# A change to a kernel

A Trainium2 kernel in raw Bass. Each change is traced through the code before it is run; then its result is given, and at the end why.

## The inputs

From the reference program:

~~~python
D_MODEL = 1024
BATCH = 1
SEQ = 256
DEPTH = 1
A_HEADS = 8
A_KV_HEADS = 2
A_HEAD_DIM = 64
IDX_HEADS = 8
IDX_DIM = 64
TOPK_MAX = 256
B_HEADS = 8
B_HEAD_DIM = 64
A_WIDTH = A_HEADS * A_HEAD_DIM
B_WIDTH = B_HEADS * B_HEAD_DIM
MIX_WIDTH = A_WIDTH + B_WIDTH
A_KV_WIDTH = A_KV_HEADS * A_HEAD_DIM
IDX_Q_WIDTH = IDX_HEADS * IDX_DIM
IN_SPLITS = (A_WIDTH, A_KV_WIDTH, A_KV_WIDTH, IDX_Q_WIDTH, IDX_DIM, IDX_HEADS,
             B_WIDTH, B_WIDTH, B_WIDTH, B_HEADS)
IN_COLS = sum(IN_SPLITS)
Q_BLOCK = 128
N_GROUPS = 4
EXPERTS_PER_GROUP = 8
N_EXPERTS = N_GROUPS * EXPERTS_PER_GROUP
TOPK_EXPERT = 2
D_FF_EXPERT = D_MODEL // 4
N_MOD = 6
EPS = 1e-6
HG_HEADS = 4
HG_KDIM = 128
HG_VDIM = 128
HG_WIDTH = HG_HEADS * HG_KDIM
CHUNK = 32
LRU_WIDTH = 512
LRU_BLOCKS = 8
LRU_BLOCK_DIM = LRU_WIDTH // LRU_BLOCKS
CONV_WIDTH = 4
LRU_C = 8.0
D_MIX = HG_WIDTH + LRU_WIDTH
D_IN = 4 * HG_WIDTH + 2 * LRU_WIDTH
D_FF = -(-8 * D_MODEL // (3 * 256)) * 256
def setup_inputs(seed=0):
    out = dict(first_inputs(seed))
    for name, value in second_inputs(seed + 1).items():
        if name != "x":
            out[name + "_2"] = value
    return out
def setup_inputs(seed=0):
    import zlib
    import numpy as np
    out = dict(_drawn_inputs(seed))
    spreads = {}
    factors = {'g_mix': 2.753,
     'g_out_a': 8.0,
     'g_out_b': 8.0,
     'g_ffn': 7.174,
     'b_group': 8.0,
     'b_router': 8.0,
     'g_final': 15.637,
     'mix_norm_w_2': 3.579,
     'hg_norm_w_2': 24.143,
     'lru_ba_2': 55.975,
     'lru_bx_2': 40.81,
     'ffn_norm_w_2': 13.013,
     'final_norm_w_2': 7.468,
     'conv_b_2': 5.985}
    for name, (base, spread) in spreads.items():
        noise = np.random.default_rng([zlib.crc32(name.encode()), seed]).standard_normal(out[name].shape)
        drawn = base * np.exp(spread * noise) if base else spread * noise
        out[name] = __import__('jax').numpy.asarray(drawn.astype(out[name].dtype))
    for name, factor in factors.items():
        out[name] = (out[name] * factor).astype(out[name].dtype)
    return out
~~~

## The kernel

This version passes the check below. Parts that the changes do not touch are left out, as marked.

~~~python
from contextlib import ExitStack
import concourse.bass as bass
from concourse import mybir
F32 = mybir.dt.float32
I32 = mybir.dt.int32
U32 = mybir.dt.uint32
ALU = mybir.AluOpType
ACT = mybir.ActivationFunctionType
AX = mybir.AxisListType
ENG = mybir.EngineType
P = 128
L = 256
BLK = L // P
D = 1024
KT = D // P
# ... lines 16 to 23 left out
EXPERTS = GROUPS * PER_GROUP
FE = 256
PAIRS = 2 * L
WIN = 64
WINDOWS = PAIRS // WIN
TEAMS = EXPERTS // 2
COLS = PAIRS + WIN
# ... lines 31 to 51 left out
FFN_N = -(-FT // FFN_STEP)
DOWN_STEP = 6
DOWN_N = -(-FT // DOWN_STEP)
HOMES = SLOTS + 2
LATE = ([("expert", e, 4 if e % HOMES == HOMES - 1 else 2) for e in range(EXPERTS)]
        + [("in2", c, 2) for c in range(4)]
        + [("out2", c, 1) for c in range(2)] + [("ffn", c, 2) for c in range(FFN_N)]
        + [("down", c, 1) for c in range(DOWN_N)])
NUMBER = {(kind, c): n for n, (kind, c, _) in enumerate(LATE)}
ADA0_OWN = ("scale 0", "scale 3", "scale 5", "scale 7", "shift 5")
XT_BANK = (2, 3, 1, 5)
STD = {"tok": 1, "b": 2, "a": 3, 3: 4, 2: 5, 4: 6, 6: 7}
SSQ = {"b": 1, "a": 2, 3: 3, 2: 4, 4: 5, 6: 6}
SUMS = {"b": 1, "a": 2, "g": 3, "x": 4, "ffn": 5, "out": 6}
SIGMOID = {"f": 1, "q": 2, "gelu": 3, "g": 4}
FOR_ACT = {"last_diff": 1, "half_power": 2, "gelu_in": 3}
SQUARED = {2: 0, 4: 2, 6: 4}
SCALED = {3: 0, 2: KT, 4: 2 * KT, 5: 3 * KT}
GROUP_COLS = 8
FIRST_TILES = 6
ROUTE_COLS = GROUP_COLS + EXPERTS
ORDER = ([("ada0", 0, 3, 0), ("ada0", 3, 2, 1), ("ada0", 7, 1, 2), ("in", 0, 1, 3), ("ada", 0, 1, 0), ("in", 1, 1, 1), ("in", 2, 2, 2), ("ada", 1, 1, 0), ("in", 3, 2, 3),
          ("ada", 2, 1, 1), ("ada", 3, 1, 0), ("in", 4, 1, 2), ("ada", 4, 1, 1), ("ada", 5, 1, 0),
          ("out", 0, 1, 1), ("out", 1, 1, 3)]
         + [(kind, c, dmas, n % HOMES if kind == "expert" else (n + 2) % SLOTS) for n, (kind, c, dmas) in enumerate(LATE)])
SLOT, ARRIVED = {}, {}
_counts = [0] * HOMES
for _kind, _c, _dmas, _slot in ORDER:
# ... lines 80 to 86 stand in the diff
for _rows, _list in ((PA_ROWS, [("c", 8), ("b_ada", 48), ("g_mix", 8), ("g_ffn", 8), ("g_final", 8)]),
                     (PB_ROWS, [("g_out_a", 4), ("g_out_b", 4), ("mix2", 8), ("ffn2", 8), ("final2", 8),
                                ("lb0", 4), ("lb1", 4), ("hg_norm", 1), ("conv_w", 16), ("conv_b", 4),
                                ("lru_ba", 4), ("lru_bx", 4), ("lru_a", 4)])):
    _at = 0
    for _name, _k in _list:
        _rows[_name] = (_at, _at + _k)
        _at += _k
PA_N = 80
N_CONST, N_PAR_A, N_PAR, N_WR = 11, 5, 16, 5
PB_N = 73
class Count:
    def __init__(self):
        self.n = 0
    def up(self, k=1):
        self.n += k
        return self.n
def build(nc, x, c, w_ada, b_ada, g_mix, w_in, b_forget, g_out_a, g_out_b, w_out, g_ffn, w_group,
          b_group, w_router, b_router, w_gate, w_up, w_down, g_final, mix_norm_w_2, w_in_2, hg_lb_2,
          hg_norm_w_2, conv_w_2, conv_b_2, lru_wa_2, lru_ba_2, lru_wx_2, lru_bx_2, lru_a_2, w_out_2,
          ffn_norm_w_2, w_gate_up_2, w_down_2, final_norm_w_2, out):
    with ExitStack() as ctx:
        def sb(name, shape, dt=F32):
            return ctx.enter_context(nc.sbuf_tensor(name, shape, dt))
        def sem(name):
            return ctx.enter_context(nc.semaphore(name))
        ring = sb("ring", [P, SLOTS, SLOT_F])
        xT = sb("xT", [P, KT, L])
        hs = sb("hs", [P, 2, KT, L])
        hT, sq = hs[:, 0], hs[:, 1]
        mixT = sb("mixT", [P, KT, L])
        tok = sb("tok", [P, BLK, D])
        ident = sb("ident", [P, P])
# ... lines 120 to 129 left out
        wins_i = sb("wins_i", [1, WINDOWS, TEAMS], I32)
# ... lines 131 to 175 left out
        xw = cut(4608, 2 * KT, WIN).rearrange("p (u k) n -> p u k n", u=2)
# ... lines 177 to 183 left out
        put = cut(8192, 2 * BLK, 2, WIN).rearrange("p (u b) h r -> p u b h r", u=2)
        put_two = cut(14240, BLK, 2, WIN)
        own_rows = sb("own_rows", [P, WINDOWS, TEAMS])[:]
        turned = cut(10240, 2, 512)
        put_both = cut(8192, 2 * BLK, 3, WIN).rearrange("p (u b) h r -> p u b h r", u=2)
        act_turned = cut(10240, 2, FE)
        put_turned = ((cut(10752, L), cut(11008, L)), (cut(8960, L), cut(13312, L)))
        y_low = (cut(9216, 512), rstd[:].rearrange("p a t -> p (a t)"))
        y_high = (cut(9728, 512), cut(14752, 512))
# ... lines 193 to 228 left out
        even_rows, odd_rows, all_rows = ident[:, 0:P:2 * Q], ident[:, Q:P:2 * Q], ident[:, 0:P:Q]
# ... lines 230 to 273 left out
        team_n = piece(304, TEAMS)
        first_n = piece(320, TEAMS)
# ... lines 276 to 288 left out
        ps = ctx.enter_context(nc.psum_tensor("ps", [P, 8, 512], F32))
# ... lines 290 to 306 left out
        sq_ready = sem("sq_ready")
# ... lines 308 to 324 left out
        htr_done, htr_taken_a = sem("htr_done"), sem("htr_taken_a")
# ... lines 326 to 333 left out
        put_done, put_taken, last_halves = sem("put_done"), sem("put_taken"), sem("last_halves")
        w_y_done, w_comb_done = sem("w_y_done"), sem("w_comb_done")
        comb_done, comb_taken = sem("comb_done"), sem("comb_taken")
# ... lines 337 to 349 left out
        raw_ready, sums_ready, u2_first = sem("raw_ready"), sem("sums_ready"), sem("u2_first")
        mix2_ready = sem("mix2_ready")
        ffn_done, ffn_silu, ffn_taken = sem("ffn_done"), sem("ffn_silu"), sem("ffn_taken")
        down_done, down_taken = sem("down_done"), sem("down_taken")
# ... lines 354 to 359 left out
        def ada_columns(c):
            n, m = ada_width(c) // P, ADA_AT[c] // P
            return slice(384 + 6 * c, 384 + 6 * c + n), slice(m, m + n)
# ... lines 363 to 377 left out
        def _(sp):
# ... lines 379 to 475 left out
            sp.wait_ge(htr_done, 2)
# ... lines 477 to 481 left out
            for team in range(HOMES // 2, TEAMS):
                sp.wait_ge(gate_up_used, team - HOMES // 2 + 1)
                if team == TEAMS - 1:
# ... lines 485 to 530 left out
        def _(pool):
            step = Count()
            pool.memset(ident[:], 0.0).then_inc(pool_step, 1)
            pool.memset(ones[:], 1.0).then_inc(consts_ready, 1)
            pool.wait_ge(pool_step, step.up(1))
            pool.affine_select(out=ident[:], in_=ident[:], compare_op=ALU.not_equal, fill=1.0, base=0,
# ... lines 537 to 590 left out
            for g, w in enumerate((lru_wa_2, lru_wx_2)):
                for odd in range(2):
                    q = slice(64 * odd, 64 * odd + 64)
# ... lines 594 to 596 left out
        def _(pe):
# ... lines 598 to 605 left out
            for q in range(4):
                for k in (2 * q, 2 * q + 1):
                    for b in range(BLK):
                        at = (k % 2) * L + b * P
                        last = pe.transpose(ps[:, XT_BANK[q], at:at + P], tok[:, b, k * P:(k + 1) * P], ident[:])
                last.then_inc(xT_tr, 1)
                if q == 1:
                    pe.wait_ge(par_a_there, 16 * N_PAR_A)
                    pe.transpose(ps[:, 7, 0:PA_N], hT[0:PA_N, 0, 0:P], ident[0:PA_N, 0:PA_N]).then_inc(par_tr, 1)
            def quarters(bank, lhsT, rhs, first=False, last=False):
                n = rhs.shape[1] // 4
                for g in range(4):
                    mm = pe.matmul(ps[Q * g:Q * g + Q, bank, 0:n], lhsT=lhsT, rhs=rhs[:, n * g:n * g + n], start=first,
                                   stop=last, skip_group_check=True)
# ... lines 620 to 639 left out
            for b in range(BLK):
                pe.wait_ge(xn_ready, b + 1)
                for k in range(KT):
                    at = (k % 2) * L + b * P
                    pe.transpose(ps[:, 4 + k // 2, at:at + P], xn[:, b, k * P:(k + 1) * P], ident[:])
# ... lines 645 to 670 left out
            def ada_cols(c):
# ... lines 672 to 682 left out
                if c == 3:
                    pe.wait_ge(wr_there, 16 * N_WR)
                    pe.wait_ge(pad_ready, 1)
                    pe.transpose(ps[0:KT, 7, 0:P], mod[:, 24:32], ident[:])
# ... lines 687 to 700 left out
            def features(ch, lo, n=P, first=False):
                w = weights("in", ch, KT, IN_WIDTH[ch])
                o = bank_of_unit()
                for k in range(KT):
                    if first:
                        pe.wait_ge(h0_v if k // 2 % 2 else h0_a, k // 4 * 2 + k % 2 + 1)
                    last = pe.matmul(o[0:n, 0:L], lhsT=w[:, k, lo:lo + n], rhs=hT[:, k, :], start=k == 0, stop=k == KT - 1)
                last.then_inc(tile_ready, 1)
            def tokens(ch, lo, n, blocks, forget_at=None):
                w = weights("in", ch, KT, IN_WIDTH[ch])
                o = bank_of_unit()
                for i, b in enumerate(blocks):
                    for k in range(KT):
                        last = pe.matmul(o[:, i * n:(i + 1) * n], lhsT=hT[:, k, b * P:(b + 1) * P],
# ... lines 715 to 720 left out
            def dots(j, done):
                if done:
                    pe.wait_ge(dots_taken, 2 * done)
                for qb, keys, o in ((slice(0, P), slice(0, P), slice(0, P)), (slice(P, L), slice(0, L), slice(P, NK))):
                    for half in range(2):
                        q = slice(64 * half, 64 * half + 64)
# ... lines 727 to 735 left out
            for b in range(BLK):
                last = pe.transpose(ps[:, 6, 8 * b:8 * b + 8], kI[64:72, b * P:(b + 1) * P], ident[64:72, 64:72])
# ... lines 738 to 747 left out
            pe.transpose(ps[:, 6, 384:384 + PB_N], mixT[0:PB_N, 0, 0:P], ident[0:PB_N, 0:PB_N]).then_inc(par_tr, 1)
# ... lines 749 to 766 left out
            for q in (slice(0, HEADS), slice(64, 64 + HEADS)):
# ... lines 768 to 771 left out
            def pair(p, half):
                q = slice(64 * half, 64 * half + 64)
# ... lines 774 to 778 left out
            def logits_of(p):
# ... lines 780 to 783 left out
                for o, qb, keys in ((slice(0, P), 0, slice(0, P)), (slice(P, NK), 1, slice(0, L))):
# ... lines 785 to 788 left out
                    if p < 4:
                        for half in range(2):
                            q = slice(64 * half, 64 * half + 64)
# ... lines 792 to 794 left out
            def turn_probs(p):
                for half in range(2):
# ... lines 797 to 799 left out
                    for s in range(3):
                        last = pe.transpose(ps[:, 4 + half, s * P:(s + 1) * P], prob[:, half, s * P:(s + 1) * P], ident[:])
                    last.then_inc(pt_done, 1)
            def values(p):
# ... lines 804 to 806 left out
                for b, o in ((0, slice(0, L)), (1, slice(P, L))):
# ... lines 808 to 860 left out
            pe.wait_ge(sums_ready, SUMS["b"])
# ... lines 862 to 870 left out
            def out_b(m):
                w = weights("out", m // 4, KT, 512)
                for k in range(4, KT):
                    last = pe.matmul(ps[:, m // 2, (m % 2) * L:(m % 2 + 1) * L], lhsT=w[:, k, (m % 4) * P:(m % 4 + 1) * P],
                                     rhs=mixT[:, k, :], start=m % 2 == 0 and k == 4, stop=k == KT - 1,
                                     skip_group_check=True)
                if m % 2:
                    last.then_inc(ob_done, 1)
            def out_a(m):
                w = weights("out", m // 4, KT, 512)
                for k in range(4):
                    last = pe.matmul(ps[:, 4 + m // 2, (m % 2) * L:(m % 2 + 1) * L],
                                     lhsT=w[:, k, (m % 4) * P:(m % 4 + 1) * P], rhs=mixT[:, k, :],
                                     start=m % 2 == 0 and k == 0, stop=k == 3, skip_group_check=True)
# ... lines 885 to 901 left out
            def out_part(kind, ch, half, tiles, last_of=None):
                w = weights(kind, ch, KT, 512)
                for m in tiles:
                    o = ps[:, m // 2, (m % 2) * L:(m % 2 + 1) * L]
                    for k in range(4 * half, 4 * half + 4):
                        last = pe.matmul(o, lhsT=w[:, k, (m % 4) * P:(m % 4 + 1) * P], rhs=mixT[:, k, :],
                                         start=last_of is None and m % 2 == 0 and k % 4 == 0,
                                         stop=last_of is not None and k % 4 == 3, skip_group_check=True)
                    if last_of is not None:
                        last.then_inc(mo_done, 1)
                        if m == tiles[-1]:
                            pe.wait_ge(mo_done, last_of)
                            pe.sem_inc(chunk_used, 1)
            pe.wait_ge(std_ready, STD["b"])
            pe.wait_ge(sums_ready, SUMS["a"])
# ... lines 917 to 920 left out
            def route_part(i):
# ... lines 922 to 924 left out
                for k in (2 * i, 2 * i + 1):
                    pe.matmul(ps[0:ROUTE_COLS, 4, 0:L], lhsT=wr[:, k, :], rhs=hT[:, k, :], start=k == 0,
# ... lines 927 to 940 left out
            for b in range(BLK):
                last = pe.transpose(ps[:, 5, b * 65:b * 65 + 65], raw_rows[0:65, b * P:(b + 1) * P], ident[0:65, 0:65])
            last.then_inc(raw_turned, 1)
            for k in range(KT):
                for b in range(BLK):
                    last = pe.transpose(ps[:, 2 * (k // 4) + b, (k % 4) * P:(k % 4 + 1) * P],
                                        hT[:, k, b * P:(b + 1) * P], ident[:])
                if k % 4 == 3:
                    last.then_inc(htr_done, 1)
# ... lines 950 to 957 left out
            pe.matmul(ps[:, 7, 0:64], lhsT=strict[:], rhs=chosen, start=True, stop=False, skip_group_check=True)
            pe.matmul(ps[:, 7, 32:96], lhsT=ones[:], rhs=first, start=False, stop=False, skip_group_check=True)
            pe.matmul(ps[:, 7, 64:96], lhsT=ones[:], rhs=R_chosen[:, 1, :], start=False, stop=True,
                      skip_group_check=True).then_inc(rank_done, 1)
# ... lines 962 to 973 left out
            def gate_up(n, u, first=False, late=False):
                for k in range(KT):
# ... lines 976 to 979 left out
                    for h in range(2):
                        last = pe.matmul(ps[WIN * h:WIN * (h + 1), 0, :].rearrange("p (g n) -> p g n", g=2),
# ... lines 982 to 984 left out
            def turn(u):
                for b in range(BLK):
                    pe.transpose(ps[:, 1, FE + b * P:FE + (b + 1) * P], put[:, u, b].rearrange("p h r -> p (h r)"), ident[:])
                for f in range(2):
                    last = pe.transpose(ps[:, 1, f * P:(f + 1) * P], act_e[:, f * P:(f + 1) * P], ident[:])
                return last
            def down(n, u):
                for h in range(2):
                    pe.wait_ge(down_there[(2 * n + h) % HOMES], DOWN_THERE[2 * n + h])
                for k in range(2):
                    for h in range(2):
                        at = k * P + WIN * h
                        for half in range(2):
                            last = pe.matmul(ps[WIN * half:WIN * (half + 1), 2, :], lhsT=turned[:, u, at:at + WIN],
# ... lines 999 to 1001 left out
            def combine(u, tiles):
                for j in tiles:
                    for half in range(2):
                        q, t = slice(WIN * half, WIN * (half + 1)), j + 4 * half
                        last = pe.matmul(ps[:, 4 + t // 2, (t % 2) * L:(t % 2 + 1) * L], lhsT=y_sb[q, j * P:(j + 1) * P],
                                         rhs=turned[q, u, FE:FE + L], start=False, stop=False, skip_group_check=True)
                return last
            def clear_banks():
                pe.wait_ge(gather_taken_a, 4)
                pe.wait_ge(gather_taken_v, 4)
                for j in range(4):
                    pe.matmul(ps[:, 4 + j, 0:8], lhsT=ones[:], rhs=turned[:, 1, 0:8], start=True, stop=False,
                              skip_group_check=True)
# ... lines 1015 to 1017 left out
            def last_halves_there():
                pe.wait_ge(last_halves, 64)
            def turn_act(n):
                for f in range(2):
                    last = pe.transpose(ps[:, 1, f * P:(f + 1) * P], act_e[:, f * P:(f + 1) * P], ident[:])
                last.then_inc(turn_done, 1)
            def turn_puts(m):
                for high in range(2):
                    for b in range(BLK):
                        last = pe.transpose(ps[:, 3, high * L + b * P:high * L + (b + 1) * P],
                                            put_both[:, m % 2, b, high:high + 2, :].rearrange("p h r -> p (h r)"), ident[:])
                last.then_inc(put_done, 1)
            def down_joined(n):
                u = n % 2
                for h in range(2):
                    pe.wait_ge(down_there[(2 * n + h) % HOMES], DOWN_THERE[2 * n + h])
                for h in range(2):
                    for k in range(2):
                        at = k * P + WIN * h
                        for half in range(2):
                            lo = (half ^ u) * 512
                            last = pe.matmul(ps[WIN * half:WIN * (half + 1), 2, :], lhsT=act_turned[:, u, at:at + WIN],
                                             rhs=expert_down(2 * n + h)[:, k, lo:lo + 512],
                                             start=k == 0 and h == 0, stop=k == 1 and h == 1)
                last.then_inc(chunk_used, 2)
            def combine_joined(m, tiles):
                for t in tiles:
                    y, p = (y_high if t // 4 else y_low)[m % 2], put_turned[m % 2][t // 4]
# ... lines 1046 to 1051 stand in the diff
                weights_there(n)
                gate_up(n, u, late=n == TEAMS - 1).then_inc(gu_done, 1)
                if u:
                    turn_puts(m)
                else:
                    pe.wait_ge(y_taken, 2 * n + 1)
                    pe.wait_ge(put_taken, m)
                    combine_joined(m - 1, JOINED[0:3])
                pe.wait_ge(act_ready, n + 2)
                turn_act(n)
                if n > 1:
                    combine_joined(m - 1, JOINED[5:8] if u else JOINED[3:5])
                pe.wait_ge(y_taken, 2 * n + 1)
                pe.wait_ge(turn_taken, n + 1)
                down_joined(n)
            def second_block():
                unit2 = Count()
                def bank2():
                    u = unit2.up() - 1
                    if u >= 8:
                        pe.wait_ge(u2_taken, u - 3)
                    elif u >= 4:
                        pe.wait_ge(u2_first, u - 3)
                    return ps[:, u % 4, :]
                def features2(ch, lo):
                    w = weights("in2", ch, KT, 768)
                    product(bank2()[:, 0:L], lambda k: w[:, k, lo:lo + P], lambda k: hT[:, k, :]).then_inc(u2_done, 1)
                def chunk2_used(units):
                    pe.wait_ge(u2_done, units)
                    pe.sem_inc(chunk_used, 1)
                chunk_there("in2", 0)
                w = weights("in2", 0, KT, 768)
                for i in range(4):
                    o = bank2()
                    for n, k in enumerate(JOINED):
# ... lines 1087 to 1091 left out
                    if i == 1:
                        pe.wait_ge(sums_ready, SUMS["g"])
                        pe.wait_ge(comb_taken, KT)
                        pe.matmul(ps[:, 5, 0:L], lhsT=ones[:], rhs=sum_gsq, start=True, stop=True).then_inc(ssq_ready, 1)
                    if i == 2:
                        pe.wait_ge(sums_ready, SUMS["x"])
                        pe.matmul(ps[:, 6, 0:L], lhsT=ones[:], rhs=sum_sq, start=True, stop=True).then_inc(ssq_ready, 1)
                o = bank2()
                for k in range(KT):
                    pe.wait_ge(scaled, SCALED[3] + k + 1)
                    last = pe.matmul(o[:, 0:L], lhsT=w[:, k, 512:640], rhs=hT[:, k, :], start=k == 0, stop=k == KT - 1)
# ... lines 1103 to 1121 left out
                for b in range(BLK):
                    product(bank2(), lambda k: hT[:, k, b * P:(b + 1) * P], lambda k: w[:, k, 0:512]).then_inc(u2_done, 1)
                pe.wait_ge(gates_ready, 8)
                pe.wait_ge(ks_ready, 1)
                for b in range(BLK):
                    for h in range(HG):
                        last = pe.transpose(ps[:, 4 + b, h * P:(h + 1) * P], ks[:, h, b * P:(b + 1) * P], ident[:])
# ... lines 1129 to 1131 left out
                for b in range(BLK):
                    t = slice(b * P, (b + 1) * P)
# ... lines 1134 to 1140 left out
                def chunk_states(chunks):
                    for ch in chunks:
                        b, r = divmod(ch, P // CHUNK)
                        rows = slice(CHUNK * r, CHUNK * (r + 1))
                        if ch >= 4:
                            pe.wait_ge(state_ready, ch - 3)
                        for h in range(HG):
                            n = slice(h * P, (h + 1) * P)
# ... lines 1149 to 1163 left out
                for h in range(HG):
                    n = slice(h * P, (h + 1) * P)
                    o = ps[:, 4 + h // 2, (h % 2) * L:(h % 2 + 1) * L]
                    for b in range(BLK):
                        pe.matmul(o[:, b * P:(b + 1) * P], lhsT=v_[:, b, n], rhs=sc_[:, b, h, :],
                                  start=h % 2 == 0 and b == 0, stop=False, skip_group_check=True)
                    for ch in range(1, CHUNKS):
                        t = slice(ch * CHUNK, (ch + 1) * CHUNK)
                        last = pe.matmul(o[:, t], lhsT=state(ch)[:, n], rhs=raw_q[:, h, t], start=False,
                                         stop=ch == CHUNKS - 1, skip_group_check=True)
# ... lines 1174 to 1191 left out
                for t in range(FT):
# ... lines 1193 to 1195 left out
                        chunk_there("ffn", ch)
                    w = weights("ffn", ch, KT, 2 * n * P)
                    if t >= 4:
                        pe.wait_ge(up_scaled, t - 3)
                    else:
                        pe.wait_ge(mo_taken, 2 * KT)
                    for half in range(2):
                        at = (half * n + i) * P
                        for k in range(KT):
                            if t == 0 and half == 0:
                                pe.wait_ge(scaled, SCALED[4] + k + 1)
                            last = pe.matmul(ps[:, t % 4, half * L:(half + 1) * L], lhsT=w[:, k, at:at + P],
                                             rhs=hT[:, k, :], start=k == 0, stop=k == KT - 1)
                    last.then_inc(ffn_done, 1)
                    if t == 1:
                        pe.wait_ge(sums_ready, SUMS["ffn"])
                        pe.matmul(ps[:, 6, 0:L], lhsT=ones[:], rhs=sq[:, 0, :], start=True, stop=True).then_inc(ssq_ready, 1)
                    if i == 0 and t:
                        pe.wait_ge(ffn_done, t)
                        pe.sem_inc(chunk_used, 1)
                    if t == FT - 1:
                        pe.wait_ge(ffn_done, FT)
                        pe.sem_inc(chunk_used, 1)
                def down_product(t, j, last=False):
                    ch, i = divmod(t, DOWN_STEP)
                    w = weights("down", ch, min(DOWN_STEP, FT - ch * DOWN_STEP), D)
                    return pe.matmul(ps[:, 4 + j // 2, (j % 2) * L:(j % 2 + 1) * L], lhsT=w[:, i, j * P:(j + 1) * P],
                                     rhs=ffn[:, t, :], start=t == 0 and j % 2 == 0, stop=t == FT - 1, skip_group_check=True)
                def turn_out(k):
                    pe.wait_ge(scaled, SCALED[5] + k + 1)
                    for b in range(BLK):
                        pe.transpose(ps[:, 2 * b + k // 4, (k % 4) * P:(k % 4 + 1) * P], hT[:, k, b * P:(b + 1) * P], ident[:])
                first_late = (DOWN_N - 1) * DOWN_STEP
                for t in range(first_late):
                    if t % DOWN_STEP == 0:
                        chunk_there("down", t // DOWN_STEP)
                    pe.wait_ge(ffn_taken, t + 1)
                    for j in range(KT):
                        last = down_product(t, j)
                    if t % DOWN_STEP == DOWN_STEP - 1:
                        last.then_inc(chunk_used, 1)
                chunk_there("down", DOWN_N - 1)
                pe.wait_ge(ffn_taken, FT)
                for i in range(4):
                    for t in range(first_late, FT):
                        for j in (2 * i, 2 * i + 1):
                            last = down_product(t, j)
                    last.then_inc(down_done, 1)
# ... lines 1244 to 1258 stand in the diff
            with pe.If(too_many < 1):
                gather()
                weights_there(0)
                gate_up(0, 0, first=True).then_inc(gu_done, 1)
                clear_banks()
                pe.wait_ge(act_ready, 2)
                turn_act(0)
                pe.wait_ge(turn_taken, 1)
# ... lines 1267 to 1276 stand in the diff
                clear_banks()
                for team in range(TEAMS):
                    weights_there(team)
                    if team == TEAMS - 1:
                        last_halves_there()
                    with pe.Fori(0, WINDOWS) as w:
                        n = w + team * WINDOWS
                        pe.wait_ge(windows_copied, n + 1)
                        gate_up(team, 0).then_inc(gu_done, 1)
                        pe.wait_ge(act_ready, n + 2)
                        turn(0).then_inc(turn_done, 1)
                        pe.wait_ge(turn_taken, n + 1)
                        down(team, 0).then_inc(w_y_done, 1)
                        pe.wait_ge(y_taken, n + 2)
                        combine(0, range(4)).then_inc(w_comb_done, 1)
# ... lines 1292 to 1298 stand in the diff
            def rows(tile, names, name):
                lo, hi = names[name]
                return hT[lo:hi, tile, 0:P]
            def rows_b(name):
                lo, hi = PB_ROWS[name]
                return mixT[lo:hi, 0, 0:P]
            for name, v in (("c", c[0]), ("b_ada", b_ada[0]), ("g_mix", g_mix[0]), ("g_ffn", g_ffn[0]),
                            ("g_final", g_final)):
                act.dma_start(rows(0, PA_ROWS, name), v.rearrange("(k p) -> k p", p=P)).then_inc(par_a_there, 16)
            def load_par_b(*names):
                for name, v in names:
                    act.dma_start(rows_b(name), v.rearrange("(k p) -> k p", p=P)).then_inc(par_there, 16)
            def std_of(i, n, bank=6, parts=1):
                act.wait_ge(ssq_ready, SSQ[i])
                act.activation(rstd[:].rearrange("p a t -> p (a t)")[:, 0:parts * L], ps[:, bank, 0:parts * L],
                               ACT.Sqrt, scale=1.0 / n, bias=EPS).then_inc(std_ready, 1)
            act.wait_ge(x_there, 16)
            for b in range(BLK):
                act.activation(xn[:, b, :], tok[:, b, :], ACT.Square, accum_out=tok_ssq[:, b:b + 1]).then_inc(act_step, 1)
            act.wait_ge(par_taken, 1)
            act.activation(silu_c[:], parA[:, 0:KT], ACT.Silu).then_inc(silu_c_ready, 1)
            act.wait_ge(act_step, BLK)
            act.activation(tok_std, tok_ssq, ACT.Sqrt, scale=1.0 / D, bias=EPS).then_inc(std_ready, 1)
            act.wait_ge(tok_rstd_ready, 1)
            for b in range(BLK):
                act.activation(xn[:, b, :], tok[:, b, :], ACT.Copy, scale=tok_std[:, b:b + 1]).then_inc(xn_ready, 1)
            for q in range(3):
                act.wait_ge(xT_tr, q + 1)
# ... lines 1327 to 1332 left out
            for k in (0, 1, 4, 5):
                act.activation(hT[:, k, :], ps[:, 4 + k // 2, (k % 2) * L:(k % 2 + 1) * L], ACT.Identity, bias=mod[:, k:k + 1],
# ... lines 1335 to 1451 left out
            for i in range(4):
                for k in (2 * i, 2 * i + 1):
                    act.wait_ge(mo_taken, k + 1)
                    act.activation(hT[:, k, :], xT[:, k, :], ACT.Copy, scale=gains[:, 1, k:k + 1]).then_inc(z_ready, 1)
# ... lines 1456 to 1460 left out
            for i in range(4):
                half, b = divmod(i, 2)
                act.wait_ge(htr_done, half + 1)
# ... lines 1464 to 1485 left out
            def team_act(n, u, fast):
                act.wait_ge(gu_done, n + 1)
                if fast:
                    act.sem_inc(gate_up_used, 1)
# ... lines 1490 to 1497 left out
                if u:
                    act.wait_ge(put_done, m + 1)
                    for high in range(2):
                        last = act.activation(put_turned[m % 2][high], ps[:, 3, high * L:(high + 1) * L], ACT.Copy)
                    last.then_inc(put_taken, 1)
                act.wait_ge(chunk_used, 2 * n + 2)
                act.activation((y_low if u else y_high)[m % 2][WIN:P], ps[WIN:P, 2, :], ACT.Copy).then_inc(y_taken, 1)
            def second_block():
                for n, k in enumerate(JOINED):
                    act.wait_ge(comb_taken, n + 1)
                    act.activation(h_raw[:, k, :], xT[:, k, :], ACT.Copy, scale=gains[:, 0, k:k + 1]).then_inc(raw_ready, 1)
                for half in range(2):
                    tiles = slice(4 * half, 4 * half + 4)
                    act.activation(sq[:, tiles, :], xT[:, tiles, :], ACT.Square).then_inc(sq_ready, 1)
# ... lines 1512 to 1515 left out
                act.sem_inc(u2_taken, 4)
# ... lines 1517 to 1582 left out
                for half in range(2):
                    for k in range(4 * half, 4 * half + 4):
                        g = PB_ROWS["ffn2"][0] + k
                        act.wait_ge(mo_taken, KT + k + 1)
                        act.activation(hT[:, k, :], xT[:, k, :], ACT.Copy, scale=parB[:, g:g + 1]).then_inc(scaled, 1)
                for half in range(2):
                    tiles = slice(4 * half, 4 * half + 4)
                    act.activation(sq[:, tiles, :], xT[:, tiles, :], ACT.Square).then_inc(sq_ready, 1)
# ... lines 1591 to 1595 left out
                for i in range(4):
                    act.wait_ge(down_taken, i + 1)
                    act.activation(sq[:, 2 * i:2 * i + 2, :], xT[:, 2 * i:2 * i + 2, :], ACT.Square).then_inc(sq_ready, 1)
# ... lines 1599 to 1604 left out
            with act.If(too_many < 1):
                take_gathered()
                for n in range(TEAMS):
                    team_act(n, n % 2, True)
                second_block()
            with act.Else():
                take_gathered()
                with act.Fori(0, TEAMS * WINDOWS) as i:
# ... lines 1613 to 1615 left out
        def _(ve):
# ... lines 1617 to 1633 left out
            for q in (slice(0, 64), slice(64, P)):
                ve.tensor_copy(head_row[q], ident[q, q.start:q.start + HEADS].unsqueeze(2).broadcast_to([64, HEADS, P])
# ... lines 1636 to 1653 left out
            for k in (2, 3, 6, 7):
                ve.tensor_scalar(hT[:, k, :], ps[:, 4 + k // 2, (k % 2) * L:(k % 2 + 1) * L], gains[:, 0, k:k + 1], mod[:, k:k + 1], ALU.mult,
                                 ALU.add).then_inc(h0_v, 1)
            def add_bias(c):
                at, m = ada_columns(c)
                ve.wait_ge(ada_done, c + 3)
                if c == 3:
# ... lines 1661 to 1666 left out
                    ve.tensor_reduce(p16, ident[:].rearrange("p (k a) -> p a k", a=16), AX.X, ALU.add).then_inc(dve_step, 1)
# ... lines 1668 to 1683 left out
            keys = (slice(0, P), slice(P, NK))
# ... lines 1685 to 1727 left out
            for q in (slice(0, HEADS), slice(64, 64 + HEADS)):
# ... lines 1729 to 1777 left out
            ve.tensor_tensor(sq[:, 4, :], sq[:, 4, :], sq[:, 5, :], ALU.add).then_inc(sums_ready, 1)
# ... lines 1779 to 1794 left out
            ve.tensor_tensor(sq[:, 0, :], sq[:, 0, :], sq[:, 2, :], ALU.add).then_inc(sums_ready, 1)
# ... lines 1796 to 1876 left out
            ve.tensor_scalar(flag_i[0:1, 0:1], most[0:1, :], float(WIN), None, ALU.is_gt).then_inc(windows_ready, 2)
# ... lines 1878 to 1896 left out
            for w in range(WINDOWS):
                ve.tensor_scalar(wins_i[0:1, w, :], starts_f[0:1, 0:EXPERTS:2], float(w * WIN), float(PAIRS), ALU.add, ALU.min
                                 ).then_inc(dve_step, 1)
            ve.wait_ge(pad_ready, 5)
            ve.tensor_tensor(rank[:, :, 0:EXPERTS].rearrange("p b (q h) -> p b q h", h=2),
                             place.rearrange("p b (q h) -> p b q h", h=2),
                             starts_f[:, 0:EXPERTS:2].unsqueeze(1).unsqueeze(3).broadcast_to([P, BLK, TEAMS, 2]),
# ... lines 1904 to 1907 left out
            ve.tensor_tensor(own_rows, first_n.unsqueeze(1).broadcast_to([P, WINDOWS, TEAMS]),
                             col_no[:, 0:PAIRS:WIN].unsqueeze(2).broadcast_to([P, WINDOWS, TEAMS]), ALU.subtract
                             ).then_inc(dve_step, 1)
            own()
            for q, op in ((slice(0, WIN), ALU.is_gt), (slice(WIN, P), ALU.is_le)):
# ... lines 1913 to 1930 left out
            pair_shape = [P, BLK, 2, WIN]
# ... lines 1932 to 1940 left out
            def put_rows_joined(n):
                rows_equal(n, col_no[:, 0:WIN]).then_inc(dve_step, 1)
# ... lines 1943 to 1945 left out
                mine = put_both[:, n // 2 % 2]
                if n % 2:
                    return ve.tensor_tensor(mine[:, :, 1, :], put_two[:, :, 0, :], put_two[:, :, 1, :], ALU.add)
                return ve.tensor_tensor(mine[:, :, 0:3:2, :], put_two[:, :, 0, :].unsqueeze(2).broadcast_to(pair_shape),
                                        put_two[:, :, 1, :].unsqueeze(2).broadcast_to(pair_shape), ALU.add)
            def copy_window(u, at, tiles=slice(0, KT)):
                return ve.tensor_copy(xw[:, u, tiles, :], xsT[:, tiles, bass.ds(at, WIN)])
            def result():
                ve.tensor_copy(y_sb, ps[:, 2, :]).then_inc(y_taken, 1)
            def load(lo, n):
                return nc.values_load_multi_w_load_instructions(
                    wins_i[:].rearrange("o w e -> o (w e)")[0:1, bass.ds(lo, n)], engines=(ENG.DVE,), min_val=0,
                    max_val=PAIRS)[1]
            put_rows_joined(0).then_inc(dve_step, 1)
            too_many = ve.value_load(flag_i[0:1, 0:1], min_val=0, max_val=1)
            starts = load(0, 2)
            own()
            ve.wait_ge(windows_ready, 2)
            ve.wait_ge(pad_ready, 5)
            ve.sem_inc(y_taken, 1)
            ve.sem_inc(act_ready, 1)
            def take_gathered(tiles):
                for j in tiles:
                    ve.wait_ge(gather_done, j + 2)
                    ve.tensor_scalar(xsT[:, j, 0:PAIRS], ps[:, j, :], shift_q[:, j:j + 1], None, ALU.add
                                     ).then_inc(gather_taken_v, 1)
                ve.wait_ge(gather_taken_v, (tiles[-1] + 1) // 2)
                ve.wait_ge(gather_taken_a, (tiles[-1] + 1) // 2)
# ... lines 1974 to 1980 stand in the diff
                    if k % 4 == 0:
                        ve.wait_ge(sq_ready, SQUARED[2] + k // 4 + 1)
                    if k == 0:
                        ve.tensor_scalar(sum_gsq, sq[:, 0, :], gsq[:, 0:1], None, ALU.mult).then_inc(dve_step, 1)
                        own()
                    elif k < KT - 1:
                        ve.scalar_tensor_tensor(sum_gsq, sq[:, k, :], gsq[:, k:k + 1], sum_gsq, ALU.mult, ALU.add
                                                ).then_inc(dve_step, 1)
                        own()
                    else:
                        ve.scalar_tensor_tensor(sum_gsq, sq[:, k, :], gsq[:, k:k + 1], sum_gsq, ALU.mult, ALU.add
                                                ).then_inc(sums_ready, 1)
                for n in (4, 2):
                    ve.tensor_tensor(sq[:, 0:n, :], sq[:, 0:n, :], sq[:, n:2 * n, :], ALU.add).then_inc(dve_step, 1)
                    own()
                ve.tensor_tensor(sum_sq, sq[:, 0, :], sq[:, 1, :], ALU.add).then_inc(sums_ready, 1)
                ve.wait_ge(std_ready, STD[3])
                ve.reciprocal(rstd[:, 1, :], rstd[:, 1, :]).then_inc(dve_step, 1)
                own()
                for k in range(KT):
                    ve.scalar_tensor_tensor(hT[:, k, :], xT[:, k, :], gains[:, 0, k:k + 1], rstd[:, 1, :],
                                            ALU.mult, ALU.mult).then_inc(scaled, 1)
                ve.memset(lx[:, :, 1:4], 0.0).then_inc(dve_step, 1)
                for i in range(4):
                    ve.wait_ge(u2_done, i + 1)
                    ve.tensor_tensor(lx[:, i, 4:4 + L], ps[:, i, 0:L], rstd[:, 1, :], ALU.mult).then_inc(u2_first, 1)
                own()
                ve.wait_ge(u2_first, 4)
# ... lines 2009 to 2081 left out
                for ch in range(CHUNKS - 1):
# ... lines 2083 to 2087 left out
                    for h in range(HG):
                        n = slice(h * P, (h + 1) * P)
# ... lines 2090 to 2108 left out
                for i in range(2):
                    h2 = slice(2 * i, 2 * i + 2)
# ... lines 2111 to 2116 left out
                    ve.wait_ge(mo_done, KT + m // 2 * 2 + 2)
                    ve.tensor_tensor(xT[:, m, :], ps[:, m // 2, (m % 2) * L:(m % 2 + 1) * L], xT[:, m, :], ALU.add
                                     ).then_inc(mo_taken, 1)
                ve.wait_ge(sq_ready, SQUARED[4] + 2)
                for n in (4, 2):
                    ve.tensor_tensor(sq[:, 0:n, :], sq[:, 0:n, :], sq[:, n:2 * n, :], ALU.add).then_inc(dve_step, 1)
                    own()
                ve.tensor_tensor(sq[:, 0, :], sq[:, 0, :], sq[:, 1, :], ALU.add).then_inc(sums_ready, 1)
                rstd_of(4)
                for t in range(FT + 1):
                    if t < FT:
                        ve.wait_ge(ffn_done, t + 1)
                        if t >= 2:
                            ve.wait_ge(ffn_taken, t - 1)
                        ve.tensor_tensor(silu_t[:, t % 2, :], ps[:, t % 4, 0:L], rstd[:, 0, :], ALU.mult
                                         ).then_inc(gate_scaled, 1)
                        ve.tensor_tensor(ffn[:, t, :], ps[:, t % 4, L:2 * L], rstd[:, 0, :], ALU.mult
                                         ).then_inc(up_scaled, 1)
                    if t:
                        ve.wait_ge(ffn_silu, t)
                        ve.wait_ge(up_scaled, t)
                        ve.tensor_tensor(ffn[:, t - 1, :], ffn[:, t - 1, :], silu_t[:, (t - 1) % 2, :], ALU.mult
                                         ).then_inc(ffn_taken, 1)
                for i in range(4):
                    ve.wait_ge(down_done, i + 1)
                    ve.tensor_tensor(xT[:, 2 * i:2 * i + 2, :], ps[:, 4 + i, :].rearrange("p (k t) -> p k t", k=2),
                                     xT[:, 2 * i:2 * i + 2, :], ALU.add).then_inc(down_taken, 1)
                    ve.wait_ge(down_taken, i + 1)
# ... lines 2145 to 2153 stand in the diff
                                if k < 5:
                                    own()
                ve.wait_ge(std_ready, STD[6])
                ve.reciprocal(out_std, out_std).then_inc(tok_rstd_ready, 1)
                ve.wait_ge(tok_rstd_ready, 2)
                for b in range(BLK):
                    ve.tensor_scalar(tok[:, b, 512:1024], ps[:, 2 * b + 1, :], out_std[:, b:b + 1], None, ALU.mult
                                     ).then_inc(otr_taken_v, 1)
            with ve.If(too_many < 1):
                ve.sem_inc(windows_copied, 1)
                take_gathered((1, 3, 5))
                copy_window(0, starts[0], slice(0, FIRST_TILES)).then_inc(first_windows, 1)
                take_gathered((7,))
                copy_window(0, starts[0], slice(FIRST_TILES, KT)).then_inc(first_windows, 1)
                for n in range(TEAMS):
                    ve.wait_ge(silu_done, n + 1)
                    ve.scalar_tensor_tensor(act_e, act_g, own_rows[:, 0, n:n + 1], ps[:, 0, FE:2 * FE], ALU.mult, ALU.mult
                                            ).then_inc(act_ready, 1)
                    if n + 1 < TEAMS:
                        if (n + 1) % 2 == 0:
                            starts = load(n + 1, 2)
                        copy_window((n + 1) % 2, starts[(n + 1) % 2])
                        put_rows_joined(n + 1).then_inc(windows_copied, 1)
                    ve.wait_ge(chunk_used, 2 * n + 2)
                    ve.tensor_copy((y_high if n % 2 else y_low)[n // 2 % 2][0:WIN], ps[0:WIN, 2, :]).then_inc(y_taken, 1)
                joined_steps = step.n
                second_block()
            with ve.Else():
                take_gathered((1, 3, 5, 7))
                for team in range(TEAMS):
                    with ve.Fori(0, WINDOWS) as w:
                        n = w + team * WINDOWS
                        copy_window(0, load(w * TEAMS + team, 1)[0])
                        rows_equal(team, col_no[:, bass.ds(w * WIN, WIN)]).then_inc(rows_found, 1)
                        ve.wait_ge(rows_found, n * 3 + 1)
                        rows_weighted(team).then_inc(rows_found, 1)
# ... lines 2190 to 2192 left out
                        mine = own_rows.rearrange("p w q -> p (w q)")[:, bass.ds(w * TEAMS + team, 1)]
# ... lines 2194 to 2198 left out
                ve.sem_inc(dve_step, fast_steps)
# ... lines 2200 to 2220 left out
~~~

## The check

Each version is built for the chip and then run in the instruction-level simulator with its race detector on. The run must end, and the outputs must be finite and agree with the reference within bounds. A version can fail by a data race, a semaphore race, a deadlock, NaN or inf, wrong values, a read of memory that it has not written, or a refusal by the build. The simulator fills memory that was never written with NaN and refuses most reads of bytes that still belong to an earlier tile.

## Change 1, to the kernel above

~~~diff
--- before.py
+++ after.py
@@ -80,7 +80,7 @@
     _counts[_slot] += 16 * _dmas
     SLOT[_kind, _c], ARRIVED[_kind, _c] = _slot, _counts[_slot]
 DOWN_THERE = {e: 16 * (e // HOMES + 1) for e in range(EXPERTS)}
-JOINED = (0, 1, 4, 5, 2, 3, 6, 7)
+JOINED = (0, 4, 1, 5, 2, 6, 3, 7)
 LAST_IN = [max(e for e in range(EXPERTS) if e % HOMES == s) for s in range(SLOTS)]
 PA_ROWS = {}
 PB_ROWS = {}
@@ -1046,6 +1046,15 @@
                     last = pe.matmul(ps[:, 4 + t // 2, (t % 2) * L:(t % 2 + 1) * L], lhsT=y[:, (t % 4) * P:(t % 4 + 1) * P],
                                      rhs=p, start=False, stop=False, skip_group_check=True)
                 return last
+            def combine_halves(n, j):
+                m = n // 2 % 2
+                for half in range(2):
+                    q, high = slice(WIN * half, WIN * (half + 1)), half ^ (n % 2)
+                    t = j + 4 * high
+                    last = pe.matmul(ps[:, 4 + t // 2, (t % 2) * L:(t % 2 + 1) * L],
+                                     lhsT=(y_high if high else y_low)[m][q, j * P:(j + 1) * P],
+                                     rhs=put_turned[m][high][q], start=False, stop=False, skip_group_check=True)
+                return last
             def next_team(n):
                 u, m = n % 2, n // 2
                 pe.wait_ge(windows_copied, n + 1)
@@ -1244,15 +1253,18 @@
                     if i:
                         turn_out(2 * i - 2)
                         turn_out(2 * i - 1)
-                turn_out(6)
-                turn_out(7)
-                pe.wait_ge(sums_ready, SUMS["out"])
-                pe.wait_ge(sq_ready, SQUARED[6] + 4)
                 for k in (0, 6, 7):
+                    if k == 0:
+                        pe.wait_ge(down_taken, 1)
+                        pe.wait_ge(sums_ready, SUMS["out"])
+                    else:
+                        pe.wait_ge(sq_ready, SQUARED[6] + 4)
                     for b in range(BLK):
                         last = pe.matmul(ps[:, 4, b:b + 1], lhsT=sq[:, k, b * P:(b + 1) * P], rhs=ones[:, 0:1],
                                          start=k == 0 and b == 0, stop=k == KT - 1, skip_group_check=True)
                 last.then_inc(ssq_ready, 1)
+                turn_out(6)
+                turn_out(7)
             pe.wait_ge(windows_ready, 2)
             pe.wait_ge(pad_ready, 5)
             too_many = pe.value_load(flag_i[0:1, 0:1], min_val=0, max_val=1)
@@ -1267,10 +1279,14 @@
                 down_joined(0)
                 for n in range(1, TEAMS):
                     next_team(n)
+                pe.wait_ge(put_taken, TEAMS // 2)
+                for j in range(4):
+                    last = combine_halves(TEAMS - 2, j)
+                last.then_inc(w_comb_done, 1)
+                pe.wait_ge(w_comb_done, 1)
                 pe.wait_ge(y_taken, 2 * TEAMS + 1)
-                pe.wait_ge(put_taken, TEAMS // 2)
-                for half in range(2):
-                    combine_joined(TEAMS // 2 - 1, JOINED[4 * half:4 * half + 4]).then_inc(comb_done, 2)
+                for j in range(4):
+                    combine_halves(TEAMS - 1, j).then_inc(comb_done, 2)
                 second_block()
             with pe.Else():
                 gather()
@@ -1292,7 +1308,7 @@
                     pe.wait_ge(w_comb_done, (team + 1) * WINDOWS)
                     pe.sem_inc(gate_up_used, 1)
                     pe.sem_inc(chunk_used, 2)
-                pe.sem_inc(comb_done, 4)
+                pe.sem_inc(comb_done, KT)
                 second_block()
         @block.scalar
         def _(act):
@@ -1974,7 +1990,7 @@
             fast_steps = 2 * (TEAMS - 1)
             def second_block():
                 for n, j in enumerate(JOINED):
-                    ve.wait_ge(comb_done, n // 4 * 2 + 2)
+                    ve.wait_ge(comb_done, n // 2 * 2 + 2)
                     ve.scalar_tensor_tensor(xT[:, j, :], ps[:, 4 + j // 2, (j % 2) * L:(j % 2 + 1) * L], mod[:, 40 + j:41 + j], xT[:, j, :], ALU.mult,
                                             ALU.add).then_inc(comb_taken, 1)
                 for k in range(KT):
@@ -2145,9 +2161,9 @@
                     for k in (2 * i, 2 * i + 1):
                         ve.tensor_scalar(hT[:, k, :], xT[:, k, :], par(parB, PB_ROWS, "final2", k), None, ALU.mult
                                          ).then_inc(scaled, 1)
-                    if i:
-                        ve.wait_ge(sq_ready, SQUARED[6] + i)
-                        for k in (2 * i - 2, 2 * i - 1):
+                    if i < 3:
+                        ve.wait_ge(sq_ready, SQUARED[6] + i + 1)
+                        for k in (2 * i, 2 * i + 1):
                             if k:
                                 ve.tensor_tensor(sq[:, 0, :], sq[:, 0, :], sq[:, k, :], ALU.add
                                                  ).then_inc(sums_ready if k == 5 else dve_step, 1)
~~~

### Trace

1. The diff in order.
 - `JOINED` becomes (0, 4, 1, 5, 2, 6, 3, 7). It orders the combine tiles in PE, the `xT` updates in VectorE and the `h_raw` writes in ScalarE.
 - `combine_halves(n, j)` is new in PE. It makes two 64-row matmuls into banks 4 to 7, from `y_low`/`y_high` and `put_turned`.
 - The end of `second_block` in PE: the ssq matmuls (bank 4, `sq`, `ssq_ready`) move in front of `turn_out(6)` and `turn_out(7)` (banks 1 and 3), with new waits on `down_taken` and split waits on `sums_ready` and `sq_ready`.
 - The fast tail: team 14 is combined early, with `w_comb_done`; team 15 is combined per j with `comb_done` +2 each.
 - The slow tail: `comb_done` goes up by KT = 8 instead of 4.
 - VectorE waits `comb_done` at n // 2 * 2 + 2 instead of n // 4 * 2 + 2.
 - The VectorE sum of squares takes pairs at i < 3, one turn earlier.

2. `JOINED` inside `next_team`: slices [0:3], [3:5] and [5:8] give (0, 4, 1), (5, 2) and (6, 3, 7), all eight tiles once. Each tile gets the same full-row product into its own columns, with `start=False`. No tile is lost or doubled.

3. Operands of `combine_halves`. For n = 14: `down_joined` with u = 0 puts low columns on partitions 0 to 63 and high columns on 64 to 127. VectorE copies to `y_low[1][0:64]`, ScalarE to `y_high[1][64:128]`. The helper with half 0 has high = 0 and reads `y_low[1][0:64]`; half 1 has high = 1 and reads `y_high[1][64:128]`. For n = 15, VectorE writes `y_high[1][0:64]` and ScalarE `y_low[1][64:128]`, which half 0 (high = 1) and half 1 (high = 0) read. The puts: an even team fills slots 0 and 2 of `put_both`, an odd one slot 1. `put_turned[1][0]` holds slot 0 over slot 1, and `put_turned[1][1]` slot 1 over slot 2. Rows 0 to 63 of low belong to team 14 and rows 64 to 127 of high too, the remainder to team 15. The products agree with the old full-row one.

4. Are the operands there? `y_taken` starts at 1 and gains 2 per team. `next_team(15)` waits for 31 before `down_joined(15)`, and 1 + 2 * 15 = 31, so team 14 is copied; the copies of team 15 need `chunk_used` 32, which comes only from that `down_joined`. `put_taken` 8 comes from ScalarE at n = 15 before its `chunk_used` wait, so no cycle arises. Team 15 waits for 33 = 2 * 16 + 1.

5. Do two row tiles meet in one bank? For n = 14, rows 0 to 63 write banks 4 and 5 and rows 64 to 127 write banks 6 and 7. For n = 15 it is the reverse. The Trainium skill's page on PSUM says that two TensorE writes from different row tiles of one tiling mode into one bank and quadrant collide. Between the teams stands `pe.wait_ge(w_comb_done, 1)`, on the last matmul of team 14, and matmuls complete in program order. Closed. The slow path uses `w_comb_done` in the other branch only, in the printed lines.

6. `comb_done` counts. Four increments of 2 give 8. VectorE waits for 2, 2, 4, 4, 6, 6, 8, 8. After j = 0, tiles 0 and 4 are complete, and they are `JOINED[0:2]`. After j = 1, tiles 1 and 5, and so on. The slow path adds 8 at once, enough for every wait. The values read are complete ones.

7. Which banks are touched meanwhile? Tile t lies in bank 4 + t // 2. At `comb_done` = 2, VectorE starts `scalar_tensor_tensor(xT[:, 0, :], ps[:, 4, 0:256], ...)`. PE has no wait between j = 0 and j = 1, so it issues `combine_halves(15, 1)`: high = 1 gives t = 5 in bank 6, columns 256 to 511; high = 0 gives t = 1 in bank 4, columns 256 to 511. These cover all 128 partitions. Does a line hold PE back until VectorE has read tile 0? The loop `for j in range(4)` contains only the matmuls. Disjoint columns do not help: the skill's PSUM page says a TensorE write and a VectorE read on one bank and quadrant collide whatever the columns. The old order (0, 1, 4, 5 first, then 2 released) finished banks 4 and 6 before releasing them. The same pair recurs at j = 2 against j = 3, banks 5 and 7. `mo_done, KT + m // 2 * 2 + 2` elsewhere releases by whole bank. So an unordered bank pair exists here on the fast path.

8. The ssq move. For k = 0, `down_taken` 1 says bank 4 was read, and `sums_ready` 6 says `sq[:, 0, :]` holds tiles 0 to 5. For k = 6 and 7, `sq_ready` + 4 covers them. VectorE's sum: i = 0 handles k = 1, i = 1 handles 2 and 3, i = 2 handles 4 and 5 with `sums_ready` at k = 5. ScalarE's square i waits only for `down_taken` i + 1, already given, so nothing blocks. `start=True` on k = 0 clears bank 4 after its reader.

9. Who now tells the readers that `turn_out(6)` and `turn_out(7)` are finished? `turn_out` holds only `pe.wait_ge(scaled, ...)` and transposes without an increment. For k = 6 and 7 they write `ps[:, 1, ...]` (b = 0) and `ps[:, 3, ...]` (b = 1). Previously `last.then_inc(ssq_ready, 1)` followed them, and in-order completion made it cover them. Now the increment precedes them, and nothing printed follows.
 The reader: VectorE waits `std_ready` STD[6] (ScalarE after `ssq_ready` 6), forms the reciprocal, waits `tok_rstd_ready` 2, then reads `ps[:, 2 * b + 1, :]`, banks 1 and 3. No term of that chain comes after the transposes. Both the bytes and the banks are shared, so the read is unordered with the writes. This is on both branches, since both call `second_block`.

10. Forecast. No operand is illegal, no count deadlocks. Two unordered PSUM pairs stand: the combine tail (banks 4 and 6, then 5 and 7, fast path) and the final transposes (banks 1 and 3, either path). The first is met earlier in the run. If timing were kind, values could be right, but with a race detector the missing order itself counts. Expected: a data race report.

Verdict before the run: it fails with a data race (chance of passing: 3 in 100).

### Result

The version failed with a data race.

~~~text
PsumBankConflict: PSUM bank conflict (core 0): DVE READ(ps) and the earlier PE WRITE(ps) both use PSUM bank 4, partitions 0-31, and nothing orders them: the earlier instruction is PE instruction #1271 and engine DVE is only synchronized with PE instructions through #1269.
Prior Instruction I-1992 :  PE Matmult out=[dt.float32@ps_set+2304:[[4096, 128], [1, 256]]] in=[dt.float32@arena_set+1017600:[[15760, 64], [1, 256]], dt.float32@rstd_set+32896:[[512, 64], [1, 128]]] start_tensor_calc=False stop_tensor_calc=False tile_size=(64, 128) tile_position=(64, 0)  update:S[comb_done]+=2
Current Instruction I-6865 : DVE TensorScalarPtr wait:S[comb_done]>=2 out=[dt.float32@xT_set:[[2048, 128], [1, 256]]] in=[dt.float32@ps_set+2048:[[4096, 128], [1, 256]], dt.float32@mod_set+40:[[48, 128], [1, 1]], dt.float32@xT_set:[[2048, 128], [1, 256]]] op0=AluOpType.mult reverse0=False op1=AluOpType.add reverse1=False apply_transpose=False is_tensor_scalar_addr=False is_scalar_tensor_tensor=True is_tensor_tensor_scan=False negate_second_output=False  update:S[comb_taken]++1
~~~

## Trying a fix

Step 7 found it: the DVE read with `comb_done` >= 2 meets PE #1271, ordered only through #1269, in bank 4. The release must cover both j of a bank pair. The unordered `turn_out(6)` and `turn_out(7)` of step 9 need a later increment that VectorE awaits.

~~~diff
--- before.py
+++ after.py
@@ -1234,5 +1234,6 @@
                     pe.wait_ge(scaled, SCALED[5] + k + 1)
                     for b in range(BLK):
-                        pe.transpose(ps[:, 2 * b + k // 4, (k % 4) * P:(k % 4 + 1) * P], hT[:, k, b * P:(b + 1) * P], ident[:])
+                        last = pe.transpose(ps[:, 2 * b + k // 4, (k % 4) * P:(k % 4 + 1) * P], hT[:, k, b * P:(b + 1) * P], ident[:])
+                    return last
                 first_late = (DOWN_N - 1) * DOWN_STEP
                 for t in range(first_late):
@@ -1265,5 +1266,5 @@
                 last.then_inc(ssq_ready, 1)
                 turn_out(6)
-                turn_out(7)
+                turn_out(7).then_inc(ssq_ready, 1)
             pe.wait_ge(windows_ready, 2)
             pe.wait_ge(pad_ready, 5)
@@ -1991,5 +1992,5 @@
             def second_block():
                 for n, j in enumerate(JOINED):
-                    ve.wait_ge(comb_done, n // 2 * 2 + 2)
+                    ve.wait_ge(comb_done, n // 4 * 4 + 4)
                     ve.scalar_tensor_tensor(xT[:, j, :], ps[:, 4 + j // 2, (j % 2) * L:(j % 2 + 1) * L], mod[:, 40 + j:41 + j], xT[:, j, :], ALU.mult,
                                             ALU.add).then_inc(comb_taken, 1)
@@ -2173,4 +2174,5 @@
                 ve.reciprocal(out_std, out_std).then_inc(tok_rstd_ready, 1)
                 ve.wait_ge(tok_rstd_ready, 2)
+                ve.wait_ge(ssq_ready, SSQ[6] + 1)
                 for b in range(BLK):
                     ve.tensor_scalar(tok[:, b, 512:1024], ps[:, 2 * b + 1, :], out_std[:, b:b + 1], None, ALU.mult
~~~

VectorE now waits for 4, then 8, so banks 4 and 6, then 5 and 7, are finished before their first read; both tails reach 8. The seventh `ssq_ready` comes from PE after the six counted ones, so ScalarE's wait for 6 stays sound, and it covers the last transposes. The open risk is left-out code: ScalarE's final reads likely use banks 0 and 2, and another use of the moved order could hide a fault. Chance of passing: 85 in 100.

The patched version passed the check.

The pass bears out the two added orders together; neither hunk was tested alone, and the patched version was not run on a chip. The patch cures both faults. It gives up the release of two tiles per trip: VectorE now waits for 4, then 8, so its updates of tiles 0 and 4 no longer overlap the matmuls of j = 1. `JOINED`, the early combine of team 14 and the moved sums stay. The forecast's ScalarE banks 0 and 2 were a guess at left-out lines.

## Why change 1 failed

The rule: a PE write and a VectorE read of one bank and quadrant need an order even at disjoint columns, as the Trainium skill's PSUM page states. Before the change, each `comb_done` release covered two whole banks, and the last `ssq_ready` increment followed `turn_out(7)`. The second rule: an increment covers only work issued up to it.

A run on a chip could go wrong too: the page reports error 1004 and wrong read data when the accesses overlap. Not run there.

The trace in hindsight. The forecast of the trace was right. Step 7 decided it: "high = 0 gives t = 1 in bank 4, columns 256 to 511", the very write in the message. The result confirms the combine pair on bank 4. Step 9's second fault, on banks 1 and 3, was not reached by that run. The patched version mends it as well, with a seventh `ssq_ready` increment on `turn_out(7)` and a VectorE wait for it before the read. That this second pair would be reported by itself is likely, not run.

To carry over. When a change releases PSUM results in smaller portions or another order, list for each semaphore value which banks, in the quadrants that the reader uses, the producer has finished, since a later write to other columns of the same bank and quadrant still conflicts with the reader unless something orders the two. When an increment is moved ahead of other work on its engine, look for readers that relied on it to cover that work.
